# A change to a kernel

A Trainium2 kernel in raw Bass. Each change is traced through the code before it is run; then its result is given, and at the end why.

## The inputs

From the reference program:

~~~python
D_MODEL = 2048
BATCH = 1
SEQ = 256
DEPTH = 1
RET_HEADS = 4
RET_HEAD_DIM = 256
RET_WIDTH = RET_HEADS * RET_HEAD_DIM
RET_CHUNK = 128
RET_ROPE_THETA = 10000.0
MOBA_HEADS = 8
MOBA_HEAD_DIM = 128
MOBA_WIDTH = MOBA_HEADS * MOBA_HEAD_DIM
MOBA_BLOCK = 256
MOBA_TOPK = 3
MOBA_Q_CHUNK = 64
ROPE_THETA = 500000.0
ROT_DIM = MOBA_HEAD_DIM // 4
D_FF = 5632
CONV_WIDTH = 3
EPS = 1e-6
IN_SIZES = (RET_WIDTH, RET_WIDTH, RET_WIDTH, RET_WIDTH,
            MOBA_WIDTH, MOBA_WIDTH, MOBA_WIDTH,
            D_MODEL, D_MODEL)
IN_TOTAL = sum(IN_SIZES)
BRANCH_WIDTH = 1024
N_BRANCH = 3
A_HEADS = 8
A_KV_HEADS = 2
A_HEAD_DIM = 128
A_WIDTH = A_HEADS * A_HEAD_DIM
IDX_HEADS = 16
IDX_DIM = 64
TOPK_MAX = 256
IDX_SCALE = (IDX_DIM ** -0.5) * (IDX_HEADS ** -0.5)
A_SCALE = A_HEAD_DIM ** -0.5
B_HEADS = 8
B_Q_RANK = 512
B_KV_RANK = 256
B_NOPE = 128
B_ROPE = 64
B_QK_DIM = B_NOPE + B_ROPE
B_V = 128
B_WIDTH = B_HEADS * B_V
B_SCALE = B_QK_DIM ** -0.5
ROPE_THETA_2 = 10000.0
def setup_inputs(seed=0):
    out = dict(first_inputs(seed))
    for name, value in second_inputs(seed + 1).items():
        if name != "x":
            out[name + "_2"] = value
    return out
def setup_inputs(seed=0):
    import zlib
    import numpy as np
    out = dict(_drawn_inputs(seed))
    spreads = {}
    factors = {'ret_norm_w': 3.061,
     'conv_b': 6.304,
     'norm_g_2': 5.932,
     'mem_norm_g_2': 8.0,
     'a_q_norm_g_2': 8.0,
     'a_k_norm_g_2': 8.0,
     'b_q_lat_norm_g_2': 8.0,
     'b_kv_lat_norm_g_2': 8.0,
     'b_q_norm_g_2': 8.0,
     'b_k_norm_g_2': 8.0,
     'c_q_norm_g_2': 8.0,
     'c_k_norm_g_2': 8.0}
    for name, (base, spread) in spreads.items():
        noise = np.random.default_rng([zlib.crc32(name.encode()), seed]).standard_normal(out[name].shape)
        drawn = base * np.exp(spread * noise) if base else spread * noise
        out[name] = __import__('jax').numpy.asarray(drawn.astype(out[name].dtype))
    for name, factor in factors.items():
        out[name] = (out[name] * factor).astype(out[name].dtype)
    return out
~~~

## The kernel

This version passes the check below. Parts that the changes do not touch are left out, as marked.

~~~python
from contextlib import ExitStack
import concourse.bass as bass
import numpy as np
from concourse import mybir
F32 = mybir.dt.float32
F32R = mybir.dt.float32r
I32 = mybir.dt.int32
ALU = mybir.AluOpType
ACT = mybir.ActivationFunctionType
AX_X = mybir.AxisListType.X
ds = bass.ds
P = 128
D = 2048
S = 256
T = S // P
FF = 5632
CH = 512
GK = 2
KT = D // P
# ... lines 20 to 25 left out
NCH = D // CH
GD = KT // GK
# ... lines 28 to 36 left out
PHASES = [
    ("moba_proj", 6 * GD, 6), ("ret_proj", 8 * GD, 8), ("merge_moba", NCH * (GD + GW), 2 * NCH),
    ("gates_ret", NCH * GD, NCH), ("up_ret", NCH * GW, NCH), ("out1", NCH * GD, NCH), ("mem0", GD, 1),
# ... lines 40 to 50 left out
PAR = {}
# ... lines 52 to 57 left out
NPAR = _columns(PAR, ("attn", KT), ("ffn", KT), ("norm2", KT), ("mem", KT), ("ret", 8), ("aq", 1), ("ak", 1),
                ("lat", 6), ("cq", 2), ("ck", 2), ("bqn", 1), ("bkn", 1), ("brope", 128), ("conv", 4 * NFT), ("rel", 32))
# ... lines 60 to 114 left out
        self.wait, self.sem, self.total, self.k, self.i, self.per = wait, sem, 0, 0, 0, 0
# ... lines 116 to 119 left out
    def enter(self, i, per):
        self.total, self.k, self.i, self.per = self.total + self.k, 0, i, per
    def leave(self, n):
        assert self.k == self.per, (self.k, self.per)
        self.total, self.k, self.i, self.per = self.total + n * self.per, 0, 0, 0
def build(nc, x_in, mem_in, w_stream, params, final_w, pos_pack, constants, out):
    with ExitStack() as ctx:
        def sem(name):
            return ctx.enter_context(nc.semaphore(name))
        START = DMA_SCRATCH + P
        cursor = [START]
        def take(nbytes):
            at = cursor[0]
            cursor[0] += nbytes
            return at
        def sb(name, shape, dt, at):
            return nc.alloc_sbuf_tensor_at(name, shape, dt, offset=at)
        KB = 1024
        at_x, at_ht, at_pa, at_pb, at_u2 = take(16 * KB), take(32 * KB), take(36 * KB), take(16 * KB), take(16 * KB)
        at_u0, at_u1 = take(16 * KB), take(16 * KB)
        X = sb("X", [P, T, D], F32, at_x)
        HT = sb("HT", [P, KT, 2, S], F32R, at_ht)
        PA = sb("PA", [P, T, 4096], F32, at_pa)
        PAC = sb("PAC", [P, 8, T, CH], F32, at_pa)
        PB = sb("PB", [P, T, D], F32, at_pb)
# ... lines 145 to 150 stand in the diff
        SGX = sb("SGX", [P, NCH * T * CH], F32, at_sgx)
        QB = sb("QB", [P, T, 1536], F32, at_pa)
        KVB = sb("KVB", [P, T, 2048], F32, at_u0)
        U = [sb("U0", [P, 8, 2, S], F32R, at_u0), sb("U1", [P, 8, 2, S], F32R, at_u1),
             sb("U2", [P, 8, 2, S], F32R, at_u2)]
        ACTT = sb("ACTT", [P, FT, 2, S], F32R, at_u0)
        FINALW = sb("FINALW", [P, D], F32, at_u0 + 8 * KB)
        FU = sb("FU", [P, FT, S + 2], F32, at_u1)
        FC = sb("FC", [P, FT, S], F32, at_u1 + 4160)
        FY = sb("FY", [P, 2, S], F32, at_u1 + 4160 + 4 * KB)
        FA = sb("FA", [P, FT, S], F32, at_pa + 16 * KB)
        FP = sb("FP", [P, FT, S], F32, at_pa + 20 * KB)
        DECAY = sb("DECAY", [P, 4, CAUS], F32, at_u2 + 8 * KB)
        CKV = sb("CKV", [P, T, 2 * W], F32, at_sgx)
        JUNK = sb("JUNK", [P, T, D], F32, at_u1)
        BIAS = sb("BIAS", [P, REL_HEADS, CAUS], F32, at_u2)
        BIASL = sb("BIASL", [P, REL_HEADS, CAUS], F32, at_u1)
        LATT = sb("LATT", [P, 6, 2, S], F32R, at_sgx + 4 * KB)
        SG = {"merge_moba": sb("SG_MOBA", [P, T, CH], F32, at_u2), "merge_c": sb("SG_C", [P, T, CH], F32, at_u2 + 12 * KB),
              "merge_a": sb("SG_A", [P, T, CH], F32, at_pa + 12 * KB)}
        TMP = sb("TMP", [P, T, CH], F32, at_pa + 16 * KB)
        SQQ = sb("SQQ", [P, T, 1536], F32, at_x)
        SQK = sb("SQK", [P, T, 8, P], F32, at_pa + 12 * KB)
        QK = sb("QK", [P, 2, T, 256], F32, at_x)
        QKT = sb("QKT", [P, 2, 2, S], F32, at_x + 4 * KB)
# ... lines 176 to 179 left out
        POSB = sb("POSB", [P, POSN], I32, at_u2 + 4 * KB)
# ... lines 181 to 204 left out
        MSC = sb("MSC", [P, T, NCH], F32, take(32))
        MST = sb("MST", [P, 2, T, 8], F32, take(128))
# ... lines 207 to 216 left out
            o, n = CON[name]
            return CONST[0:rows, o:o + n]
        def par(name, k=0, n=1):
            o = k + PAR[name][0]
            return PARAM[:, ds(o, n)]
        def gate_chunk(col):
            return SGX[:, ds(col * T, T * CH)].rearrange("p (t n) -> p t n", t=T)
        ident = con("ident")
        IK, IW, KV_LAT, KPE = slice(0, 64), 64, slice(80, 336), slice(336, 400)
        PB_KV, PB_Z, PB_KPE = slice(512, 768), 768, slice(768 + W, 768 + W + 64)
        def rows(dram):
            return dram.rearrange("(t p) d -> p t d", p=P)
        raw_landed = [sem(f"raw_landed{s}") for s in range(RING)]
        hi_split = sem("hi_split")
        lo_split = sem("lo_split")
        group_used = sem("group_used")
        prod_free = sem("prod_free")
        ffn_free = sem("ffn_free")
        ffn_copied = sem("ffn_copied")
        ffn_sum = sem("ffn_sum")
        ffn_conv = sem("ffn_conv")
        ffn_silu = sem("ffn_silu")
        ffn_prod = sem("ffn_prod")
        ffn_hi = sem("ffn_hi")
# ... lines 241 to 246 stand in the diff
        warm_ready = sem("warm_ready")
        attn_loaded = sem("attn_loaded")
        par_loaded = sem("par_loaded")
        pos_loaded = sem("pos_loaded")
        norm_ms = sem("norm_ms")
        norm_rstd = sem("norm_rstd")
        norm_rows = sem("norm_rows")
        x_sq = sem("x_sq")
        tr_done = sem("tr_done")
        tr_hi = sem("tr_hi")
        tr_lo = sem("tr_lo")
        qk_raw = sem("qk_raw")
        qk_ms = sem("qk_ms")
        qk_fixed = sem("qk_fixed")
        qk_tr = sem("qk_tr")
        qkt_ready = sem("qkt_ready")
        scores = sem("scores")
        maxima = sem("maxima")
        probs = sem("probs")
        pt_done = sem("pt_done")
        pt_ready = sem("pt_ready")
        pv_done = sem("pv_done")
        o_ms = sem("o_ms")
        o_rstd = sem("o_rstd")
# ... lines 271 to 291 left out
        x_back = sem("x_back")
        idx_fixed = sem("idx_fixed")
        idx_tr = sem("idx_tr")
        idx_ready = sem("idx_ready")
        idx_dots = sem("idx_dots")
        idx_relu = sem("idx_relu")
        idx_sum = sem("idx_sum")
        sel_ready = sem("sel_ready")
        a_ms = sem("a_ms")
        bq_sq = sem("bq_sq")
        bk_sq = sem("bk_sq")
        bq_ms = sem("bq_ms")
        bk_ms = sem("bk_ms")
        lat_ms = sem("lat_ms")
        lat_rstd = sem("lat_rstd")
        lat_rows = sem("lat_rows")
        half_done = sem("half_done")
        out_ready = sem("out_ready")
        out_stored = sem("out_stored")
        dve_chain = sem("dve_chain")
        pool_chain = sem("pool_chain")
        act_chain = sem("act_chain")
        pool_held = sem("pool_held")
        block = ctx.enter_context(nc.Block())
        MOBA = dict(d=[128], causal=True, dv=128, scale=128 ** -0.5, u=1)
# ... lines 317 to 323 stand in the diff
            return [k for k in range(2 * q + 2 if q else 0, 2 * q + 4) if k < KT]
        PAIRS = 8
        TOPK_AT = 2 * PAIRS + 2
        def h3_tiles(p):
            return range(3 * p - 26 if p > 9 else 0, min(3 * p - 23, KT)) if p >= 9 else ()
        def merged_tiles(p):
            c, r = p // GW - 1, p % GW
            return [4 * c + 2 * (r - 1), 4 * c + 2 * (r - 1) + 1] if r in (1, 2) and c >= 0 else []
        @block.sync
        def _(sp):
            stream = w_stream.rearrange("g p (k n) -> g p k n", k=GK)
            def load(g, g_index, slot):
                sp.dma_start(RAW[:, slot], stream[g_index].rearrange("g p k n -> (g p) k n")).then_inc(raw_landed[slot], 16)
            for g in range(RING):
                cols = slice(g * CH, (g + 1) * CH)
                sp.dma_start(X[:, :, cols], rows(x_in)[:, :, cols]).then_inc(x_first[g], 16)
                load(g, ds(g, 1), g)
            with sp.Fori(1, GROUPS // RING) as r:
                for s in range(RING):
                    sp.wait_ge(lo_split, r * RING + (s + 1 - RING))
                    load(None, ds(r * RING + s, 1), s)
            for g in range(GROUPS // RING * RING, GROUPS):
                sp.wait_ge(lo_split, g + 1 - RING)
                load(g, ds(g, 1), g % RING)
        @block.gpsimd
        def _(pool):
# ... lines 350 to 362 left out
            def rotate(x1, x2, cos, sin, t1, t2, last_sem):
# ... lines 364 to 367 left out
                link(pool.tensor_tensor(x1, x1, t1, ALU.subtract))
# ... lines 369 to 387 left out
            with pool.Fori(0, 4) as h:
# ... lines 389 to 391 left out
                for a in range(2):
# ... lines 393 to 397 left out
                    link(pool.tensor_tensor(y1, y1, tmp, ALU.subtract))
# ... lines 399 to 411 left out
            with pool.Fori(0, NCH) as i:
                for seg in range(3):
# ... lines 414 to 416 left out
                    pool.tensor_tensor(DI[:], q, k, ALU.subtract).then_inc(dist_ready, 1)
# ... lines 418 to 436 left out
            with pool.Fori(0, 2) as i:
                for p in range(4):
                    hold(idx_tr, At(1 + p, i, 4).count())
                    src = PAC[:, ds(i + 5, 1), :, p * P:(p + 1) * P].rearrange("p a t d -> p (a t) d")
                    pool.tensor_copy(QK[:, 0, :, 0:P], src).then_inc(idx_fixed, 1)
# ... lines 442 to 467 left out
            with pool.Fori(0, 4) as i:
# ... lines 469 to 481 left out
                gains = par("brope", 0, 128).rearrange("p (a d) -> p a d", a=2).unsqueeze(2).broadcast_to([P, 2, T * 2, 64])
# ... lines 483 to 489 left out
        def _(pe):
# ... lines 491 to 506 left out
            def product(g, n, j, nq, left, steps=None, before=None, cols=CH):
                pe.wait_ge(prod_free, n.count(1))
                for q in range(nq):
                    if before:
                        before(j + q)
                    rows_product(g, n.base, j + q, q, nq, left, cols)
                    if steps:
                        steps(j + q)
            def products(name, parts, i, steps=None, before=None):
                per = sum(nq for nq, _ in parts)
                j = 0
                for m, (nq, left) in enumerate(parts):
                    g, n = At(GROUP0[name], i, per), At(PROD0[name] + m, i, len(parts))
                    product(g, n, j, nq, left, (lambda p: steps(i, p)) if steps else None, before)
                    j += nq
            def product_loop(name, iters, parts, steps=None, first=0):
                with pe.Fori(first, iters) as i:
                    products(name, parts, i, steps)
            def straight(name, count, nq, left, steps=None, before=None):
                for m in range(count):
                    product(At(GROUP0[name]), At(PROD0[name] + m), m * nq, nq, left, steps, before)
            def transposes(name, src, ks):
                for k in ks:
                    at = TR[name] + k
                    if at >= 4:
                        pe.wait_ge(tr_lo, at - 3)
                    for t in range(T):
                        ins = pe.transpose(PS[:, 4 + at % 4, t * P:(t + 1) * P], src[:, t, k * P:(k + 1) * P], ident)
                    ins.then_inc(tr_done, 1)
            def as_it_arrives(name, src):
                def before(q):
# ... lines 538 to 540 left out
                    transposes(name, src, pairs_ahead(q))
                    pe.wait_ge(tr_lo, TR[name] + 2 * q + 2)
                return before
# ... lines 544 to 600 left out
            def first_group():
                pe.wait_ge(x_first[0], 16)
                transposes("h1", X, pairs_ahead(0))
# ... lines 604 to 610 left out
                pe.wait_ge(tr_lo, GK)
# ... lines 612 to 621 left out
            arriving = as_it_arrives("h1", X)
# ... lines 623 to 647 left out
                                    OH[:, k.base % 2, 4 * b:4 * b + 4, :].rearrange("p q s -> p (q s)"), start=True, stop=True)
                ins.then_inc(bias_done, 1)
            pe.wait_ge(rel_lo, 1)
            product_loop("gates_ret", 2, [(GD, HT)] * 2, bias_step)
            pe.wait_ge(head_out, RET0 + 4 + 1)
            def up_steps(name, chunks_before):
                def steps(p):
                    if merged_tiles(p):
                        if name == "merged1":
                            pe.wait_ge(bias_copied, NBIAS + 1)
                        pe.wait_ge(merged_ready, chunks_before + p // GW)
                        transposes(name, MERGED[name], merged_tiles(p))
                return steps
            def out_steps(name, chunks_before):
                def steps(p):
                    if p in (1, 2):
                        pe.wait_ge(merged_ready, chunks_before + NCH)
                        transposes(name, MERGED[name], merged_tiles(NCH * GW + p))
                def before(p):
                    if p in (0, 6):
                        pe.wait_ge(tr_lo, TR[name] + (12 if p == 0 else KT))
                return steps, before
            straight("up_ret", NCH, GW, U[0], up_steps("merged1", 0))
            steps, before = out_steps("merged1", 0)
            def mem0_steps(p):
# ... lines 673 to 685 stand in the diff
                pe.wait_ge(ffn_free, u.count(1))
                for q in range(GD):
                    if before:
                        before(q)
                    def body(slot):
                        late = q == 0 and products_before is not None
                        for fs in ((2, 3), (0, 1)) if late else (range(FT),):
                            if late and 0 in fs:
                                pe.wait_ge(prod_free, 2 + products_before)
                            for kk in range(GK):
                                k = q * GK + kk
                                for f in fs:
                                    pe.matmul(PS[:, half + f, :], WH[:, slot, kk, f * P:(f + 1) * P], HT[:, k, :, :],
                                              start=k == 0, stop=False, skip_group_check=True)
                                for f in fs:
                                    ins = pe.matmul(PS[:, half + f, 0:S], WL[:, slot, kk, f * P:(f + 1) * P], HT[:, k, 0, :],
                                                    start=False, stop=k == KT - 1, skip_group_check=True)
                        return ins
                    group(g, j + q, body)
            def ffn_down(g, u, j, blk, products_before=None):
                for c in range(NCH):
                    v = At(u.base + c // 2, u.i, u.per)
                    if c % 2 == 0:
                        pe.wait_ge(ffn_free, v.count(1))
                    if c == 0:
# ... lines 711 to 726 left out
            def h2_rest(q):
                if q < 4:
                    pe.wait_ge(norm_rows, 3)
                    transposes("h2", ROWS, [8 + 2 * q, 9 + 2 * q])
                pe.wait_ge(tr_lo, TR["h2"] + 2 * q + 2)
# ... lines 732 to 739 left out
            straight("mem1", 1, GD, MEMT)
            ffn_down(At(GROUP0["ffn_down"]), At(4 * FB - 2), 0, At(FB - 1), PROD0["mem2"])
            pe.wait_ge(ffn_free, 2 + 4 * FB - 1)
            def h3_steps(p):
                if p == 9:
                    pe.wait_ge(norm_rows, 5)
                transposes("h3", ROWS, h3_tiles(p))
            straight("mem2", 2, GD, MEMT, h3_steps)
            pe.wait_ge(tr_lo, TR["h3"] + KT)
# ... lines 749 to 776 left out
            def latent_tiles(_, p):
                if 3 <= p < 6:
                    pe.wait_ge(lat_rows, 1)
                    transposes("lat", PB, [2 * p - 6, 2 * p - 5])
# ... lines 781 to 787 left out
            pe.wait_ge(tr_lo, TR["lat"] + 6)
# ... lines 789 to 856 left out
            straight("up_b", NCH, GW, U[2], up_steps("merged2", NCH))
            steps, before = out_steps("merged2", NCH)
            straight("out2", NCH - 1, GD, HT, steps, before)
# ... lines 860 to 877 left out
        def _(act):
            ch = Chain(act.wait_ge, act_chain)
            link = ch.link
            def split(g, j):
# ... lines 882 to 884 left out
                act.activation(WH[:, g.slot(j)], RAW[:, g.slot(j)], ACT.Copy).then_inc(hi_split, 1)
            def evacuate(n, end, dst):
                act.wait_ge(group_used, end)
                pair = 2 * (n.base % 2)
                act.activation(dst, PS[:, pair:pair + 2, :], ACT.Copy).then_inc(prod_free, 1)
            def evacuations(name, g, i, p, per_iter, dst, func=ACT.Copy, x_scale=False):
                if p % GD == GD - 1:
# ... lines 892 to 895 left out
                    o = dst(i * (per_iter * CH) + c * CH if n.per else c * CH)
# ... lines 897 to 900 left out
            def scaled_by_x(o, pair, func):
                for t in range(T):
                    ins = act.activation(o[:, t], PS[:, pair + t, :], func, scale=XR[:, t:t + 1])
                return ins
            def project(name, iters, dst, steps=None, links=0, first=0, func=ACT.Copy):
                with act.Fori(first, iters) as i:
                    ch.enter(i, links)
                    g = At(GROUP0[name], i, 2 * GD)
                    for p in range(2 * GD):
                        split(g, p + RING)
                        evacuations(name, g, i, p, 2, dst, func, name in ("moba_proj", "ret_proj", "gates_ret"))
                        if steps:
                            steps(i, p)
                ch.leave(iters - first)
            def mean_squares(pairs, scale, done, junk=None):
                for n, (src, acc) in enumerate(pairs):
                    o = junk if junk is not None else PS[:, 4:8, :].rearrange("p b n -> p (b n)")
                    ins = act.activation(o, src, ACT.Square, scale=scale, accum_out=acc)
# ... lines 919 to 921 left out
            def transposed(name, dst, ks, gain):
                for k in ks:
                    at = TR[name] + k
                    act.wait_ge(tr_done, at + 1)
                    act.activation(dst[:, k, 0, :], PS[:, 4 + at % 4, 0:S], ACT.Copy,
                                   scale=par(gain, k) if gain else 1.0).then_inc(tr_hi, 1)
            def head_transpose(br, H, gains, parts=2):
                act.wait_ge(qk_tr, H.count(2))
                for a in range(parts):
                    whole = len(set(br["d"])) == 1 and not gains
                    for c, n in enumerate([P] if whole else br["d"]):
                        w = S * len(br["d"]) if whole else S
                        dst = QKT[:, a].rearrange("p c s -> p (c s)")[0:n, c * S:c * S + w]
                        ins = act.activation(dst, PS[0:n, 4 + a, c * S:c * S + w], ACT.Copy,
                                             scale=par(gains[a], c) if gains and c < PAR[gains[a]][1] else 1.0)
# ... lines 937 to 943 left out
            def head_probs(br, H):
                act.wait_ge(pt_done, H.count(1))
                n = CAUS if br["causal"] else 512
                act.activation(PT[:, 0:n], PS[:, 7, 0:n], ACT.Copy).then_inc(pt_ready, 1)
            def head_output(br, H, h):
                act.wait_ge(ot_done, H.count(1))
                nd = br["dv"] // P
                for c in range(nd):
                    dst = U[br["u"]][:, ds(h * nd + c, 1), 0, :]
                    ins = act.activation(dst, PS[:, 5:6, c * S:(c + 1) * S], ACT.Copy,
                                         scale=par("ret", h * nd + c) if br is RET else 1.0)
# ... lines 955 to 963 left out
            act.dma_start(PARAM[:, 0:KT], params[:, 0:KT]).then_inc(attn_loaded, 16)
# ... lines 965 to 967 left out
            act.activation(JK[:, 0:2], JK[:, 0:2], ACT.Copy)
# ... lines 969 to 972 left out
            transposed("h1", HT, pairs_ahead(0)[0:2], "attn")
            split(At(0), 0)
            transposed("h1", HT, pairs_ahead(0)[2:], "attn")
            split(At(0), 1)
            for q in range(1, GD):
                for j in range(SPLIT_FIRST[q - 1] + 1, SPLIT_FIRST[q] + 1):
                    split(At(0), j)
                transposed("h1", HT, pairs_ahead(q), "attn")
            g = At(GROUP0["moba_proj"])
            for p in range(GD - 1, 2 * GD):
                if p >= GD:
                    split(g, p + RING)
                if p == GD - 1:
                    act.dma_start(CONST[:, NFIRST:NCON], constants[:, NFIRST:NCON]).then_inc(tables_loaded, 16)
                    act.dma_start(PARAM[:, KT:], params[:, KT:]).then_inc(par_loaded, 16)
                    act.dma_start(POSI[:], pos_pack[:, POSN:POSN + 2]).then_inc(pos_loaded, 16)
                    act.dma_start(DECAY[:].rearrange("p h n -> p (h n)"), constants[:, NCON:]).then_inc(decay_loaded, 16)
                if p in (GD, GD + 1):
# ... lines 991 to 993 left out
                    ins = act.activation(JUNK[:, t, :], X[:, t, :], ACT.Square, scale=D ** -0.5, accum_out=XR[:, t:t + 1])
                    if t:
                        ins.then_inc(norm_ms, 1)
                if p in (GD + 3, 2 * GD - 1):
# ... lines 998 to 1000 left out
                    scaled_by_x(MQKV[:, :, c * CH:(c + 1) * CH], 2 * c, ACT.Copy).then_inc(prod_free, 1)
            act.wait_ge(par_loaded, 16)
            act.activation(REL[:, 0, :], par("rel", 0, 32), ACT.Copy).then_inc(rel_hi, 1)
            act.wait_ge(ang_ready, 1)
            act.wait_ge(tables_loaded, 16)
            for a in range(2):
                act.activation(ROPE[:, 1, a], ANG[:, 0], ACT.Sin)
                ins = act.activation(ROPE[:, 0, a], ANG[:, 1], ACT.Sin, scale=-1.0, bias=con("hpi"))
# ... lines 1009 to 1018 left out
            def merge(name, iters, chunks, links=0, steps=None):
                per = chunks * (GD + GW)
                with act.Fori(0, iters) as i:
                    ch.enter(i, links)
                    g = At(GROUP0[name], i, per)
                    for p in range(per):
                        split(g, p + RING)
                        if steps:
                            steps(i, p)
# ... lines 1028 to 1050 left out
            def bias_step(i, p):
# ... lines 1052 to 1057 left out
                act.activation(BE[:].rearrange("p (b q) s -> p b (q s)", b=2), PS[0:64, 4:6, :], ACT.Copy).then_inc(bias_copied, 1)
# ... lines 1059 to 1061 left out
            act.dma_start(MEMR[:], rows(mem_in)).then_inc(mem_loaded, 16)
            project("gates_ret", 2, gate_chunk, bias_step, func=ACT.Sigmoid)
            for p in range(NCH * GW):
                split(At(GROUP0["up_ret"]), p + RING)
                if p == 1:
                    act.wait_ge(bias_stored, 16 * (NBIAS + 1))
                if p % GW == 1:
                    cols = slice(p // GW * CH, (p // GW + 1) * CH)
                    act.dma_start(X[:, :, cols], rows(x_in)[:, :, cols]).then_inc(x_loaded, 16)
                transposed("merged1", HT, merged_tiles(p), None)
                if p == 3:
                    act.wait_ge(mem_loaded, 16)
                    for t in range(T):
                        ins = act.activation(JUNK[:, t, :], MEMR[:, t, :], ACT.Square, scale=D ** -0.5, accum_out=MS[:, t:t + 1])
                    ins.then_inc(norm_ms, 1)
            def chunk_squares(c):
                act.wait_ge(prod_free, 2 + PROD0["out1"] + c + 1)
                if c == 0:
                    act.wait_ge(norm_ms, 2)
                for t in range(T):
                    ins = act.activation(JUNK[:, t, c * CH:(c + 1) * CH], X[:, t, c * CH:(c + 1) * CH], ACT.Square,
                                         scale=D ** -0.5, accum_out=MSC[:, t, c:c + 1])
                return ins
            for p in range(NCH * GD):
                split(At(GROUP0["out1"]), p + RING)
                if p in (1, 2):
# ... lines 1088 to 1095 stand in the diff
                g = At(GROUP0["mem0"])
                evacuations("mem0", g, 0, p, 1, lambda c: CKV[:, :, c:c + CH])
                split(g, p + RING)
                if p == 0:
                    chunk_squares(NCH - 1).then_inc(x_sq, 1)
                if p >= 4:
                    transposed("h2", HT, [2 * p - 8, 2 * p - 7], "ffn")
            def up_copy(u, end, f, tile):
                act.wait_ge(group_used, end)
                if tile.per or tile.base >= FT:
                    act.wait_ge(ffn_sum, tile.count(1 - FT))
                act.activation(FC[:, f, :], PS[:, 4 * (u.base % 2) + f, 0:S], ACT.Copy).then_inc(ffn_copied, 1)
            def silu(tile, f, blk):
                act.wait_ge(ffn_conv, tile.count(1))
                act.activation(FA[:, f, :], FY[:, f % 2, :], ACT.Silu).then_inc(ffn_silu, 1)
            def block_hi(blk, end):
                act.wait_ge(ffn_prod, blk.count(1))
                if end is not None:
                    act.wait_ge(group_used, end)
                act.activation(ACTT[:, :, 0, :], FP[:], ACT.Copy).then_inc(ffn_hi, 1)
            g0 = GROUP0["ffn"]
            for p in range(2 * GD):
                if p < 4:
                    transposed("h2", HT, [8 + 2 * p, 9 + 2 * p], "ffn")
                split(At(g0), p + RING)
# ... lines 1121 to 1146 left out
            for p in range(2 * GD):
# ... lines 1148 to 1152 left out
                if p in (4, 5):
                    act.wait_ge(x_done, p - 2)
                    ins = act.activation(PS[:, 4:8, :].rearrange("p b n -> p (b n)"), X[:, p - 4, :], ACT.Square,
                                         scale=D ** -0.5, accum_out=MST[:, 0, 0, p - 4:p - 3])
# ... lines 1157 to 1163 left out
                transposed("h3", HT, h3_tiles(p), "norm2")
# ... lines 1165 to 1183 left out
            with act.Fori(0, 4) as i:
                ch.enter(i, 3)
                g = At(GROUP0["a_proj"], i, 2 * GD)
                for p in range(2 * GD):
                    split(g, p + RING)
                    if p % GD == GD - 1:
                        c = p // GD
                        dst = PAC[:, ds(i * 2 + c, 1)].rearrange("p a t n -> p (a t) n")
                        evacuate(At(PROD0["a_proj"] + c, i, 2), g.count(p + 1), dst)
# ... lines 1193 to 1197 left out
            def index_step(p):
                if p % 2 and p // 2 < PAIRS:
                    act.wait_ge(idx_tr, p // 2 + 2)
                    if p == 1:
                        act.activation(QKT[:, 1, 0, :], PS[:, 5, 0:S], ACT.Copy)
                    act.activation(QKT[:, 0, 0, :], PS[:, 4, 0:S], ACT.Copy).then_inc(idx_ready, 1)
# ... lines 1204 to 1211 left out
                elif p > TOPK_AT:
                    for src, acc in squares[4 * (p - TOPK_AT - 1):4 * (p - TOPK_AT)]:
                        link(act.activation(JK[:, 0:P], src, ACT.Square, scale=P ** -0.5, accum_out=acc))
            def latent_squares(t):
                act.activation(JUNK[:, t, 0:512], PB[:, t, 0:512], ACT.Square, scale=512 ** -0.5, accum_out=MS[:, t:t + 1])
                act.activation(JUNK[:, t, 512:768], PAC[:, 7, t, KV_LAT], ACT.Square, scale=1 / 16.0, accum_out=MS[:, 2 + t:3 + t])
                return act.activation(JUNK[:, t, 768:832], PAC[:, 7, t, KPE], ACT.Square, scale=192 ** -0.5,
# ... lines 1219 to 1231 left out
            def gates_b(name, chunk, count, steps=None):
                for p in range(count * GD):
                    split(At(GROUP0[name]), p + RING)
                    evacuations(name, At(GROUP0[name]), 0, p, count, lambda c: gate_chunk(chunk * CH + c), ACT.Sigmoid)
                    if steps:
                        steps(p)
            def latent_steps(p):
                if p == 2:
                    act.activation(PB[:, :, PB_Z:PB_Z + W], PB[:, :, PB_Z:PB_Z + W], ACT.Silu).then_inc(gate_ready, 1)
                elif 3 <= p < 6:
                    transposed("lat", LATT, [2 * p - 6, 2 * p - 5], "lat")
# ... lines 1243 to 1250 left out
            scale = 192 ** -0.5
            def square_q(c):
                act.wait_ge(prod_free, 2 + n0 + c + 1)
                cols = slice(c * CH, (c + 1) * CH)
                return act.activation(SQQ[:, :, cols], QB[:, :, cols], ACT.Square, scale=scale)
            def square_k(c):
                act.wait_ge(prod_free, 2 + n0 + 3 + c + 1)
                src = KVB[:, :, c * CH:(c + 1) * CH].rearrange("p t (h d) -> p t h d", h=2)[:, :, :, 0:P]
                return act.activation(SQK[:, :, 2 * c:2 * c + 2, :], src, ACT.Square, scale=scale)
# ... lines 1260 to 1276 left out
            def b_step(i, p):
                H = At(B0, i, 1)
                if p == 1:
                    act.wait_ge(qk_tr, H.count(2))
                    act.activation(BQT[:, 0:2, :], PS[:, 4, :].rearrange("p (r s) -> p r s", r=2), ACT.Copy, scale=par("bqn"))
                    act.activation(BQT[:, 2:4, :], PS[:, 5, :].rearrange("p (r s) -> p r s", r=2), ACT.Copy, scale=par("bkn"))
                    act.activation(BQT[:, 4:6, :], PS[:, 6, :].rearrange("p (a s) -> p a s", a=2), ACT.Copy).then_inc(qkt_ready, 1)
# ... lines 1284 to 1290 left out
                elif p == 6:
                    act.wait_ge(pt_done, H.count(1))
                    act.activation(BPT[:], PS[:, 4:6, 0:CAUS], ACT.Copy).then_inc(pt_ready, 1)
                elif p == 9:
                    act.wait_ge(ot_done, H.count(1))
                    act.activation(U[2][:, ds(i * 2, 2), 0, :], PS[:, 7, :].rearrange("p (r s) -> p r s", r=2),
                                   ACT.Copy).then_inc(ot_hi, 1)
# ... lines 1298 to 1301 left out
            for p in range(NCH * GW):
                split(At(GROUP0["up_b"]), p + RING)
                transposed("merged2", HT, merged_tiles(p), None)
            for p in range(NCH * GD):
                if p + RING < NCH * GD:
                    split(At(GROUP0["out2"]), p + RING)
                if p in (1, 2):
                    transposed("merged2", HT, merged_tiles(NCH * GW + p), None)
# ... lines 1310 to 1319 left out
        def _(dve):
            ch = Chain(dve.wait_ge, dve_chain)
            link = ch.link
            def split(g, j):
                dve.wait_ge(hi_split, g.count(j + 1))
                s = g.slot(j)
                dve.tensor_tensor(WL[:, s], RAW[:, s], WH[:, s].bitcast(F32), ALU.subtract).then_inc(lo_split, 1)
            def stream(name, iters, per, steps=None, first=0):
                with dve.Fori(first, iters) as i:
                    for p in range(per):
                        split(At(GROUP0[name], i, per), p + RING)
                        if steps:
                            steps(i, p)
            def scaled_rows(dst, src, t, gain=None, cols=slice(0, D), inv=MS):
                if gain is None:
                    return dve.tensor_scalar(dst[:, t, cols], src[:, t, cols], inv[:, t:t + 1], None, ALU.mult)
                return dve.scalar_tensor_tensor(out=dst[:, t, cols], in0=src[:, t, cols], scalar=MS[:, t:t + 1],
                                                in1=gain, op0=ALU.mult, op1=ALU.mult)
            def rows_by_halves(n):
                dve.wait_ge(norm_rstd, n)
                for cols in (slice(0, D // 2), slice(D // 2, D)):
                    for t in range(T):
                        ins = scaled_rows(ROWS, X, t, cols=cols)
                    ins.then_inc(norm_rows, 1)
            def transposed(name, dst, ks, gain):
                for k in ks:
                    at = TR[name] + k
                    dve.wait_ge(tr_hi, at + 1)
                    hi, ps = dst[:, k, 0, :].bitcast(F32), PS[:, 4 + at % 4, 0:S]
                    if gain:
                        ins = dve.scalar_tensor_tensor(out=dst[:, k, 1, :], in0=ps, scalar=par(gain, k), in1=hi,
                                                       op0=ALU.mult, op1=ALU.subtract)
                    else:
                        ins = dve.tensor_tensor(dst[:, k, 1, :], ps, hi, ALU.subtract)
                    ins.then_inc(tr_lo, 1)
            def head_scores(br, H, M, h):
# ... lines 1356 to 1361 left out
                if br["causal"]:
                    mask = BIAS[:, ds(h, 1), :].rearrange("p a n -> p (a n)") if br is ASP else con("mask")
                    link(dve.scalar_tensor_tensor(out=SC[:, 0:CAUS], in0=PS[:, 6, 0:CAUS], scalar=br["scale"], in1=mask,
                                                  op0=ALU.mult, op1=ALU.add))
                    cut, end = P, CAUS
                else:
                    link(dve.tensor_scalar(SC[:], PS[:, 6, :], br["scale"], None, ALU.mult))
# ... lines 1369 to 1389 left out
            def head_output(br, H, h):
                dve.wait_ge(ot_hi, H.count(1))
                nd = br["dv"] // P
                for c in range(nd):
# ... lines 1394 to 1396 left out
                    if br is RET:
                        ins = dve.scalar_tensor_tensor(out=lo, in0=ps, scalar=par("ret", h * nd + c), in1=hi,
                                                       op0=ALU.mult, op1=ALU.subtract)
                    else:
                        ins = dve.tensor_tensor(lo, ps, hi, ALU.subtract)
# ... lines 1402 to 1410 left out
            transposed("h1", HT, pairs_ahead(0)[0:2], "attn")
            split(At(0), 0)
            transposed("h1", HT, pairs_ahead(0)[2:], "attn")
            split(At(0), 1)
            for q in range(1, GD):
                for j in range(SPLIT_FIRST[q - 1] + 1, SPLIT_FIRST[q] + 1):
                    split(At(0), j)
                transposed("h1", HT, pairs_ahead(q), "attn")
# ... lines 1419 to 1421 left out
            dve.tensor_tensor(REL[:, 1, :], par("rel", 0, 32), REL[:, 0, :].bitcast(F32), ALU.subtract).then_inc(rel_lo, 1)
# ... lines 1423 to 1450 left out
            def merge(name, iters, chunks, merged, links=0, steps=None):
                add = name == "merge_a"
                per = chunks * (GD + GW)
                with dve.Fori(0, iters) as i:
                    ch.enter(i, links)
                    g = At(GROUP0[name], i, per)
                    for p in range(per):
                        split(g, p + RING)
                        if steps:
                            steps(i, p)
# ... lines 1461 to 1476 left out
            merge("merge_moba", NCH, 1, MERGED["merged1"], 0, ret_step)
# ... lines 1478 to 1494 left out
            ch.leave(2)
            def up_chunk(name, merged, c):
                n, end = PROD0[name] + c, GROUP0[name] + (c + 1) * GW
                cols = slice(c * CH, (c + 1) * CH)
                dve.wait_ge(group_used, end)
                ps = PS[:, 2 * (n % 2):2 * (n % 2) + 2, :]
                gated = gate_chunk(c * CH)
                dve.tensor_tensor(gated, ps, gated, ALU.mult).then_inc(prod_free, 1)
                dve.wait_ge(prod_free, 2 + n + 1)
                dve.tensor_tensor(merged[:, :, cols], merged[:, :, cols], gated, ALU.add).then_inc(merged_ready, 1)
            dve.wait_ge(prod_free, 2 + PROD0["up_ret"])
            for p in range(NCH * GW):
                split(At(GROUP0["up_ret"]), p + RING)
                transposed("merged1", HT, merged_tiles(p), None)
                if p % GW == GW - 1:
                    up_chunk("up_ret", MERGED["merged1"], p // GW)
                if p in (8, 12):
                    dve.wait_ge(norm_rstd, 2)
                    ins = scaled_rows(MEMR, MEMR, p // 4 - 2)
                    if p == 12:
                        ins.then_inc(norm_rows, 1)
            def residual(name, p):
                c = p // GD
                n = PROD0[name] + c
# ... lines 1519 to 1531 stand in the diff
                split(At(GROUP0["mem0"]), p + RING)
                if p == 1:
                    dve.wait_ge(x_sq, 1)
                    dve.tensor_reduce(MS[:, 0:T], MSC[:], AX_X, ALU.add).then_inc(norm_ms, 1)
                    link(dve.memset(FU[:, :, 0:2], 0.0))
                if p == 2:
                    rows_by_halves(3)
                if p >= 4:
                    transposed("h2", HT, [2 * p - 8, 2 * p - 7], "ffn")
            def up_sums(u, tile):
                for f in range(FT):
                    dve.wait_ge(ffn_copied, tile.count(f + 1))
                    dve.tensor_tensor(FU[:, f, 2:S + 2], PS[:, 4 * (u.base % 2) + f, S:2 * S], FC[:, f, :], ALU.add).then_inc(ffn_sum, 1)
                dve.wait_ge(ffn_sum, tile.count(FT))
                dve.sem_inc(ffn_free, 1)
            def conv(f, tile, feature, silu_done):
                z, y = FU[:, f, :], FY[:, f % 2, :]
                if silu_done is not None:
                    dve.wait_ge(ffn_silu, silu_done)
                link(dve.tensor_scalar(y, z[:, 2:S + 2], par("conv", feature * 4 + 2), par("conv", feature * 4 + 3),
                                       ALU.mult, ALU.add))
                link(dve.scalar_tensor_tensor(out=y, in0=z[:, 1:S + 1], scalar=par("conv", feature * 4 + 1), in1=y,
                                              op0=ALU.mult, op1=ALU.add))
                dve.scalar_tensor_tensor(out=y, in0=z[:, 0:S], scalar=par("conv", feature * 4), in1=y,
                                         op0=ALU.mult, op1=ALU.add).then_inc(ffn_conv, 1)
# ... lines 1557 to 1562 left out
            def block_lo(blk):
                dve.wait_ge(ffn_hi, blk.count(1))
                dve.tensor_tensor(ACTT[:, :, 1, :], FP[:], ACTT[:, :, 0, :].bitcast(F32), ALU.subtract).then_inc(ffn_lo, 1)
# ... lines 1566 to 1573 left out
            for p in range(2 * GD):
                if p < 4:
                    transposed("h2", HT, [8 + 2 * p, 9 + 2 * p], "ffn")
# ... lines 1577 to 1617 left out
            for p in range(2 * GD):
# ... lines 1619 to 1622 left out
                if p == 6:
                    dve.wait_ge(norm_rstd, 5)
                    for t in range(T):
                        scaled_rows(ROWS, X, t, inv=MST[:, 0, 0]).then_inc(norm_rows, 1)
                transposed("h3", HT, h3_tiles(p), "norm2")
# ... lines 1628 to 1645 left out
            def topk_round(r):
                src = left
                if r == 0:
                    src = masked
                    link(dve.tensor_tensor(masked[:, 0:CAUS], PT[:, 0:CAUS], con("mask"), ALU.add))
                for t, cols in halves:
                    ins = dve.max(M8[:, t, :], src[:, cols])
                link(ins)
                for t, cols in halves:
                    ins = dve.match_replace(left[:, cols], M8[:, t, :], src[:, cols], TAKEN)
# ... lines 1656 to 1658 left out
            for p in range(3 * GD):
                split(At(GROUP0["b_proj"]), p + RING)
                if p % 2 and 3 <= p < TOPK_AT:
                    k = (p - 3) // 2
                    dve.wait_ge(idx_relu, k + 2)
                    for j, src in enumerate((SC, PR)):
                        for t, cols in halves:
                            w = PAC[:, 7, t, IW + 2 * k + j:IW + 2 * k + j + 1]
                            ins = dve.scalar_tensor_tensor(out=PT[:, cols], in0=src[:, cols], scalar=w, in1=PT[:, cols],
# ... lines 1668 to 1678 left out
            for p in range(GD):
# ... lines 1680 to 1686 left out
                if 3 <= p < 6:
                    transposed("lat", LATT, [2 * p - 6, 2 * p - 5], "lat")
# ... lines 1689 to 1701 left out
            merge("merge_c", 2, 2, MERGED["merged2"], 4 * 2, a_step)
# ... lines 1703 to 1714 left out
            def b_step(i, p):
# ... lines 1716 to 1732 left out
                elif p == 9:
                    dve.wait_ge(ot_hi, H.count(1))
                    u = U[2][:, ds(i * 2, 2)]
                    dve.tensor_tensor(u[:, :, 1, :], PS[:, 7, :].rearrange("p (r s) -> p r s", r=2), u[:, :, 0, :].bitcast(F32),
                                      ALU.subtract).then_inc(head_out, 1)
            merge("merge_a", NCH, 1, MERGED["merged2"], 2, b_step)
# ... lines 1739 to 1741 left out
            for p in range(NCH * GW):
                split(At(GROUP0["up_b"]), p + RING)
                transposed("merged2", HT, merged_tiles(p), None)
                if p % GW == GW - 1:
                    up_chunk("up_b", MERGED["merged2"], p // GW)
            dve.wait_ge(x_back, 16)
            for p in range(NCH * GD):
                if p + RING < NCH * GD:
                    split(At(GROUP0["out2"]), p + RING)
                if p in (1, 2):
                    transposed("merged2", HT, merged_tiles(NCH * GW + p), None)
# ... lines 1753 to 1765 left out
def lay_out(x):
# ... lines 1767 to 1784 left out
    mem = groups_of(x["w_mem_kv_2"][0])
    put(mem[0:1])
    for b in range(FB + 1):
# ... lines 1788 to 1790 left out
        else:
            put(mem[1:2])
        if b:
            put(groups_of(down[(b - 1) * CH:b * CH]))
    put(mem[2:4])
# ... lines 1796 to 1811 left out
    def par(name, value):
        o, n = PAR[name]
        pack[:, o:o + n] = value
    def columns(v):
        return v.reshape(-1, P).T
    par("attn", columns(x["attn_norm_w"]))
    par("ffn", columns(x["ffn_norm_w"]))
    par("norm2", columns(x["norm_g_2"]))
    par("mem", columns(x["mem_norm_g_2"]))
    par("ret", columns(x["ret_norm_w"]))
    par("aq", columns(x["a_q_norm_g_2"]))
    par("ak", columns(x["a_k_norm_g_2"]))
    par("lat", np.concatenate([columns(x["b_q_lat_norm_g_2"]), columns(x["b_kv_lat_norm_g_2"])], 1))
    par("cq", columns(x["c_q_norm_g_2"]))
    par("ck", columns(x["c_k_norm_g_2"]))
    par("bqn", x["b_q_norm_g_2"][:, 0:P].T)
    par("bkn", x["b_k_norm_g_2"][:, 0:P].T)
    par("brope", np.concatenate([x["b_q_norm_g_2"][:, P:], x["b_k_norm_g_2"][:, P:]], 1))
    taps = np.concatenate([x["conv_w"][0], x["conv_b"]], 0)
    par("conv", taps.reshape(4, NFT, P).transpose(2, 1, 0).reshape(P, -1))
# ... lines 1832 to 1834 left out
    par("rel", table)
# ... lines 1836 to 1858 left out
~~~

## The check

Each version is built for the chip and then run in the instruction-level simulator with its race detector on. The run must end, and the outputs must be finite and agree with the reference within bounds. A version can fail by a data race, a semaphore race, a deadlock, NaN or inf, wrong values, a read of memory that it has not written, or a refusal by the build. The simulator fills memory that was never written with NaN and refuses most reads of bytes that still belong to an earlier tile.

## Change 1, to the kernel above

~~~diff
--- before.py
+++ after.py
@@ -145,6 +145,7 @@
         ROWS = sb("ROWS", [P, T, D], F32, at_pa)
         MEMR = sb("MEMR", [P, T, D], F32, at_pa + 16 * KB)
         MEMT = sb("MEMT", [P, KT, 2, S], F32R, at_pb)
+        MEMX = sb("MEMX", [P, KT, S], F32, at_u2)
         MQKV = sb("MQKV", [P, T, 3 * W], F32, at_pb)
         MERGED = {"merged1": sb("MERGED1", [P, T, D], F32, at_pb), "merged2": sb("MERGED2", [P, T, D], F32, at_pa + 20 * KB)}
         at_sgx = take(16 * KB)
@@ -241,6 +242,9 @@
         ffn_lo = sem("ffn_lo")
         x_first = [sem(f"x_first{c}") for c in range(NCH)]
         x_loaded = sem("x_loaded")
+        mem_turned = sem("mem_turned")
+        mem_hi = sem("mem_hi")
+        mem_lo = sem("mem_lo")
         con_loaded = sem("con_loaded")
         tables_loaded = sem("tables_loaded")
         decay_loaded = sem("decay_loaded")
@@ -317,7 +321,7 @@
         RET = dict(d=[128, 128], causal=True, dv=256, scale=None, u=0)
         CMEM = dict(d=[128, 128], causal=False, dv=256, scale=256 ** -0.5, u=0)
         ASP = dict(d=[128], causal=True, dv=128, scale=128 ** -0.5, u=1)
-        TR = {"h1": 0, "merged1": 16, "mem": 32, "h2": 48, "h3": 64, "lat": 80, "merged2": 86}
+        TR = {"h1": 0, "merged1": 16, "h2": 32, "h3": 48, "lat": 64, "merged2": 70}
         BIAS_AT = (2, 4, 7, 10, 12, 15)
         SPLIT_FIRST = (1, 2, 3, 5, 6, 7, 8, 11)
         def pairs_ahead(q):
@@ -673,13 +677,8 @@
                 if p >= 4:
                     pe.wait_ge(norm_rows, 2)
                     transposes("h2", ROWS, [2 * p - 8, 2 * p - 7])
-            def out1_steps(p):
-                steps(p)
-                if 4 <= p < 4 + KT:
-                    pe.wait_ge(norm_rows, 1)
-                    transposes("mem", MEMR, [p - 4])
-            straight("out1", NCH, GD, HT, out1_steps, before)
-            pe.wait_ge(tr_lo, TR["mem"] + KT)
+            straight("out1", NCH, GD, HT, steps, before)
+            pe.wait_ge(mem_lo, KT)
             straight("mem0", 1, GD, MEMT, mem0_steps)
             def ffn_up(g, u, j, before=None, products_before=None):
                 half = 4 * (u.base % 2)
@@ -1088,8 +1087,11 @@
                     transposed("merged1", HT, merged_tiles(NCH * GW + p), None)
                 if p == 3:
                     act.dma_start(FINALW[:], final_w.partition_broadcast(P)).then_inc(fw_loaded, 16)
-                if 4 <= p < 4 + KT:
-                    transposed("mem", MEMT, [p - 4], "mem")
+                if 20 <= p < 28:
+                    act.wait_ge(mem_turned, 16)
+                    for k in (2 * p - 40, 2 * p - 39):
+                        act.activation(MEMT[:, k, 0, :], MEMX[:, k], ACT.Copy,
+                                       scale=par("mem", k)).then_inc(mem_hi, 1)
                 if p % GD == 1 and p > GD:
                     chunk_squares(p // GD - 1)
             for p in range(GD):
@@ -1519,13 +1521,23 @@
                 dve.wait_ge(group_used, GROUP0[name] + p + 1)
                 o = X[:, :, c * CH:(c + 1) * CH]
                 return dve.tensor_tensor(o, PS[:, 2 * (n % 2):2 * (n % 2) + 2, :], o, ALU.add)
+            def turn_memory(a, b):
+                src = MEMR[32 * a:32 * a + 32].rearrange("p t (k d) -> p t k d", k=KT)[:, :, :, 32 * b:32 * b + 32]
+                dst = MEMX[32 * b:32 * b + 32].rearrange("p k (t s) -> p t k s", t=T)[:, :, :, 32 * a:32 * a + 32]
+                dve.transpose(dst, src).then_inc(mem_turned, 1)
             dve.wait_ge(x_loaded, 16 * NCH)
             for p in range(NCH * GD):
                 split(At(GROUP0["out1"]), p + RING)
                 if p in (1, 2):
                     transposed("merged1", HT, merged_tiles(NCH * GW + p), None)
-                if 4 <= p < 4 + KT:
-                    transposed("mem", MEMT, [p - 4], "mem")
+                if 4 <= p < 20:
+                    dve.wait_ge(norm_rows, 1)
+                    turn_memory((p - 4) // 4, (p - 4) % 4)
+                if 20 <= p < 28:
+                    for k in (2 * p - 40, 2 * p - 39):
+                        dve.wait_ge(mem_hi, k + 1)
+                        dve.scalar_tensor_tensor(out=MEMT[:, k, 1, :], in0=MEMX[:, k], scalar=par("mem", k),
+                                                 in1=MEMT[:, k, 0, :].bitcast(F32), op0=ALU.mult, op1=ALU.subtract).then_inc(mem_lo, 1)
                 if p % GD == GD - 1:
                     residual("out1", p).then_inc(prod_free, 1)
             for p in range(GD):
~~~

### Trace

1. The diff, hunk by hunk.
   - `MEMX` [P, 16, 256] F32 is placed at `at_u2`.
   - Three semaphores are added: `mem_turned`, `mem_hi`, `mem_lo`.
   - `TR` loses "mem"; h2, h3, lat and merged2 drop by 16.
   - PE: `out1_steps` and its memory transposes go. The wait `tr_lo >= TR["mem"] + KT` becomes `mem_lo >= KT`.
   - ACT: the hi copy of MEMT moves from trips p = 4..19 to p = 20..27, two tiles a trip, reading MEMX.
   - DVE: 16 block transposes MEMR to MEMX at p = 4..19, then the lo parts at p = 20..27.

2. Addresses. `at_pb` takes 16 KB and `at_u2` is the next `take`, so `at_u2 = at_pb + 16384`. One MEMX tile k is 256 × 4 = 1024 bytes, at `at_u2 + 1024k`, and sixteen fill u2 exactly. MEMT is [P, 16, 2, 256] in 4-byte elements, 32768 bytes from `at_pb`, so it covers PB and all of u2. Tile k starts at `at_pb + 2048k`. For k >= 8 its hi half is at `at_u2 + 2048(k-8)`, which is the bytes of MEMX tile 2k-16. Its lo half is the bytes of MEMX tile 2k-15. The source and the result therefore share memory.

3. Does the transpose give the right layout? For a, b in 0..3, the source is MEMR partitions 32a..32a+31 with free dims (t 2, k 16, d 32). The destination is MEMX partitions 32b..32b+31 with (t, k, s 32). VectorE transposes independent 32×32 blocks, as the Trainium skill's VectorE page states. Block (t, k) sends MEMR[32a+i, t, 128k+32b+j] to MEMX[32b+j, k, 128t+32a+i]. That is the full transpose, and the 16 pairs of p = 4..19 cover every byte. Trip 4 is (0,0), trip 11 is (1,3), trip 19 is (3,3). Each instruction has a single SBUF input, so the rule on two inputs in different quadrants does not arise. The skill does not say whether a 4-byte block transpose is allowed; no printed line refuses it.

4. Are MEMR rows ready? DVE executes `dve.wait_ge(norm_rows, 1)`, and the scaled rows post that increment at up_ret p = 12 on the second row tile. The first tile's rows at p = 8 precede it on the same in-order engine, with other DVE work between. That dependency is satisfied.

5. Are the old contents of u2 and PB still needed? The former code already wrote MEMT tiles 8..15 into u2 in out1, from p = 12; the new code writes u2 from p = 4. DECAY and SG_MOBA serve retention and merge_moba, before up_ret. PE waits `head_out, RET0 + 4 + 1` before up_ret. BIAS also sits in u2; the old MEMT covered it there as well, so its contents must be written after mem2, though those lines are left out. MERGED1 in PB is last transposed at p = 2 and ACT first writes MEMT at p = 20, behind `mem_turned >= 16`. DVE posts those increments after its own `tr_hi` waits for merged1, which need PE's transposes finished.

6. Counts. `mem_turned` reaches 16 from 16 transposes. `mem_hi` and `mem_lo` each reach 16 from k = 0..15: p = 20 gives k 0,1; p = 24 gives 8,9; p = 27 gives 14,15. PE's `mem_lo >= 16` is met after DVE's p = 27, and the out1 products do not depend on it. No cycle appears. Each semaphore has one incrementing engine.

7. TR renumbering. All offsets drop by 16, so `at % 4` keeps its PSUM banks. h2 starts at 32, following merged1's 16..31. lat 64 gives merged2 64 + 6 = 70. The counts stay continuous, and `at - 3` for h2 tile 0 is 29, already reached. Nothing is broken here.

8. Does the overlay survive the tile loop on one engine's side? For DVE lo of tile k >= 8, the write lands on MEMX tile 2k-15. At k = 8 that is tile 1, at k = 14 tile 13, at k = 15 tile 15 itself. ACT has read all of these, since DVE waits `mem_hi, k + 1` and 2k-15 <= k. At k = 15 input and output are the same bytes in place, element for element. The lo writes are ordered after ACT's reads.

9. Does it survive ACT's hi writes? ACT's hi for tile k writes MEMX tile 2k-16, which DVE must still read for lo of tile 2k-16. At p = 24, k = 8 overwrites tile 0, read by DVE at p = 20. At p = 26, k = 13 overwrites tile 10, read at p = 25. At p = 27, k = 14 overwrites tile 12, read at p = 26. These three might be covered by waits inside ACT's `split`, whose lines are left out.

10. The last tile of p = 27 is k = 15. `MEMT[:, 15, 0, :]` is at `at_u2 + 2048*7 = at_u2 + 14336`, and `MEMX[:, 14]` is at `at_u2 + 1024*14 = at_u2 + 14336`. They are the same bytes, 1024 long. DVE reads `MEMX[:, 14]` after `dve.wait_ge(mem_hi, 15)`, which ACT posts when hi of k = 14 completes. ACT then issues k = 15 with nothing between: the loop body is only the activation, and `act.wait_ge(mem_turned, 16)` stands before the loop and is long met.

11. Could any earlier wait close that? No. DVE's read cannot start before ACT's k = 14 completes, and no ACT wait stands between k = 14 and k = 15. A wait in `split` precedes k = 14, so it cannot depend on a read that itself needs k = 14. The read and the write are unordered on every schedule. If ACT wins, lo of tile 14 is computed from scaled tile-15 data, a finite but wrong value. The race is already there whichever wins.

12. Remaining places. `chunk_squares` at p = 25 writes JUNK in u1 and touches neither MEMX nor MEMT; p = 27 has no call. mem0 reads MEMT only after `mem_lo >= 16`, which implies all hi writes. FU's memset is in u1. Nothing else is disturbed.

13. Weighing. The certain fault is ACT's hi write of tile 15 against DVE's read of MEMX tile 14, with possible weaker cousins at p = 24..27. Wrong values would be only a consequence, and the race detector should meet the conflicting access first. A refusal of the transpose form is a small residual possibility. The forecast is a data race.

Verdict before the run: it fails with a data race (chance of passing: 4 in 100).

### Result

The version failed with a data race.

~~~text
RaceCondition: Single-core race (core 0)
WRITE(MEMT_56) without proper synchronization with prior op READ(MEMX_57) which is DVE instruction #411, but this WRITE is only synchronized with DVE instructions through #410.
Prior Instruction I-10998 : DVE TensorScalarPtr wait:S[mem_hi]>=1 out=[dt.float32r@MEMT_56_set+256:[[8192, 128], [1, 256]]] in=[dt.float32@MEMX_57_set:[[4096, 128], [1, 256]], dt.float32@PARAM_110_set+48:[[598, 128], [1, 1]], dt.float32@MEMT_56_set:[[8192, 128], [1, 256]]] op0=AluOpType.mult reverse0=False op1=AluOpType.subtract reverse1=False apply_transpose=False is_tensor_scalar_addr=False is_scalar_tensor_tensor=True is_tensor_tensor_scan=False negate_second_output=False  update:S[mem_lo]++1
Current Instruction I-8459 : ACT Activation wait:S[mem_turned]>=16 out=[dt.float32r@MEMT_56_set+4096:[[8192, 128], [1, 256]]] in=[dt.float32@MEMX_57_set+2048:[[4096, 128], [1, 256]], 0, dt.float32@PARAM_110_set+56:[[598, 128], [1, 1]], 0] func=ActivationFunctionType.Copy  update:S[mem_hi]++1
~~~

## Trying a fix

Step 9 lists this pair, leaving its cover open: `MEMT_56_set+4096` is hi of tile 8, over MEMX tile 0, which DVE #411 reads. ACT knows DVE only through #410. Step 10's pair is the same fault, so every k >= 8 needs `mem_lo >= 2k-15`.

~~~diff
--- before.py
+++ after.py
@@ -1091,4 +1091,6 @@
                     act.wait_ge(mem_turned, 16)
                     for k in (2 * p - 40, 2 * p - 39):
+                        if k >= KT // 2:
+                            act.wait_ge(mem_lo, 2 * k - 15)
                         act.activation(MEMT[:, k, 0, :], MEMX[:, k], ACT.Copy,
                                        scale=par("mem", k)).then_inc(mem_hi, 1)
~~~

Before hi of tile k overwrites MEMX tile 2k-16, ACT now waits until DVE has finished lo of that tile. The last wait, `mem_lo >= 15`, needs only `mem_hi >= 15`, which tile 14 has posted, so no cycle forms. Left open are DVE lo writes over tiles DVE itself read just before, kept by queue order alone, and the values of the 4-byte block transpose. Both look sound. Chance of passing: 85 in 100.

The patched version failed with a data race.

~~~text
RaceCondition: Single-core race (core 0)
WRITE(MEMT_56) without proper synchronization with prior op READ(MEMX_57) which is DVE instruction #412, but this WRITE is only synchronized with DVE instructions through #411.
Prior Instruction I-11008 : DVE TensorScalarPtr wait:S[mem_hi]>=2 out=[dt.float32r@MEMT_56_set+768:[[8192, 128], [1, 256]]] in=[dt.float32@MEMX_57_set+256:[[4096, 128], [1, 256]], dt.float32@PARAM_110_set+49:[[598, 128], [1, 1]], dt.float32@MEMT_56_set+512:[[8192, 128], [1, 256]]] op0=AluOpType.mult reverse0=False op1=AluOpType.subtract reverse1=False apply_transpose=False is_tensor_scalar_addr=False is_scalar_tensor_tensor=True is_tensor_tensor_scan=False negate_second_output=False  update:S[mem_lo]++1
[cut]
~~~

### A second try, on top of the first

The first fault is gone: DVE lo of tile 0, #411, is now covered, and another that it hid shows. The current instruction is cut off. The prior one is lo of tile 1, #412, which waits `mem_hi >= 2` and reads MEMX tile 1 at element 256. Hi of tile 8 covers only tile 0, and hi of tile 9 waits for `mem_lo >= 3`. The writer is therefore very likely DVE's own lo of tile 8, which lands on tile 2*8-15 = 1. Its wait `mem_hi >= 9` brings back only the `mem_lo >= 1` that ACT saw, hence #411. Step 8 ordered these lo writes after ACT's reads, not after DVE's own. Lo of k needs `mem_lo >= 2k-14` for k = 8..14; tile 15 is in place. A wait for `mem_lo >= k` on DVE supplies all of these directly.

~~~diff
--- before.py
+++ after.py
@@ -1539,4 +1539,6 @@
                     for k in (2 * p - 40, 2 * p - 39):
                         dve.wait_ge(mem_hi, k + 1)
+                        if k >= KT // 2:
+                            dve.wait_ge(mem_lo, k)
                         dve.scalar_tensor_tensor(out=MEMT[:, k, 1, :], in0=MEMX[:, k], scalar=par("mem", k),
                                                  in1=MEMT[:, k, 0, :].bitcast(F32), op0=ALU.mult, op1=ALU.subtract).then_inc(mem_lo, 1)
~~~

Lo of tile k now starts only after DVE's own lo parts 0..k-1 have completed, and 2k-14 <= k for k up to 14, so each overwritten tile has been read. Tile 15 waits for 15, never for its own increment, so no deadlock arises. ACT's waits stay as they are. The remaining risk lies in accesses not yet reached and in the values of the 4-byte block transpose. Chance of passing: 85 in 100.

The patched version passed the check.

The pass confirms both waits together. ACT's wait cures the cross-engine race; DVE's, never run alone, asks for more than `2k-14` at k = 8..13. The change stays whole, but ACT can no longer run its last hi copies ahead of DVE's lo parts. The first try's "Both look sound" was wrong for the DVE overwrites: the next run refused a tile overwrite that rested on queue order alone. Its message is cut before the writer; the writer is inferred from the addresses and from the pass after a wait was added on DVE alone. That wait is shown only to satisfy the check. The patched version was not run on a chip.

## Why change 1 failed

A write must be ordered after every earlier read of the same bytes, as the first message demands. Before the change the copies into `MEMT` did not overwrite their own source: the lo and hi parts read their source from PSUM, and `MEMR` lies outside `MEMT`. The only wait in ACT's branch of these copies, `act.wait_ge(mem_turned, 16)`, covers the transposes but no lo part.

The second run, with the pass that followed, shows that the check asks the same within one engine: a DVE write over a tile that DVE read needs a wait that covers the read's completion, or an explicit drain, not queue order.

A chip is exposed to the ACT race too: the Trainium skill's overview says engines are ordered only by semaphores, and that unsynced access is a real hazard. The likeliest damage is at k = 15 against tile 14, giving a wrong lo part (not run). Whether the DVE pair would go wrong on a chip was not shown.

The trace in hindsight. The forecast was right. Steps 2, 10 and 11 hold, though the check stopped first at an earlier pair, which step 9 had left open as one that "might be covered by waits inside ACT's `split`". The result settles that doubt for that pair, so step 13's "possible weaker cousins" include a real race. Step 8 asked only about ACT's reads and left out DVE's own, which the second run brought up. Step 5 on `BIAS` being written after mem2 still rests on left-out lines. The doubt about a 4-byte block transpose in step 3 is settled for the build and simulator only, since the patched version keeps it.

To carry over. When a scratch buffer is laid inside the destination of the copy that reads it and two engines share that copy, map each destination tile to the source tile it overwrites, for both halves, and look for a wait, direct or carried through another engine's wait, that orders the write after the last earlier read of that tile by each engine, its own included (for its own reads an explicit drain serves too). The read that the writing instruction itself makes in place, as lo of tile 15 does, needs none.
